# A change to a kernel

A Trainium2 kernel in raw Bass. Each change is traced through the code before it is run; then its result is given, and at the end why.

## The inputs

From the reference program:

~~~python
D_MODEL = 1024
BATCH = 1
SEQ = 512
DEPTH = 2
DEC_BATCH = 8
DEC_SEQ = 8
PAST_LEN = 2048
PAGE_SIZE = 128
N_MIXERS = 2
N_MLA_LAYERS = (DEPTH + N_MIXERS - 1) // N_MIXERS
N_SSM_LAYERS = DEPTH // N_MIXERS
N_HEADS = 16
D_NOPE = 64
D_ROPE = 32
D_V = 64
Q_LORA = 512
KV_LORA = 256
ROPE_THETA = 10000.0
Q_BLOCK = 128
D_IN_MLA = Q_LORA + KV_LORA + D_ROPE
GROUP_SIZE = 16
N_GROUPS = D_MODEL // GROUP_SIZE
STATE_DIM = 64
DT_MIN = 1e-3
DT_MAX = 1e-1
D_FF = 4 * D_MODEL
EPS = 1e-6
kernel_name = "hybrid_mla_s5_decoder_step"
~~~

The reference program's inputs, by name, type and shape:

~~~text
x_prompt: float32 [1, 512, 1024]
x_sample: float32 [8, 8, 1024]
cache_ckv: float32 [1, 160, 128, 256]
cache_kpe: float32 [1, 160, 128, 32]
state_ssm_re: float32 [1, 8, 64, 64]
state_ssm_im: float32 [1, 8, 64, 64]
page_table: int32 [8, 16]
norm_mix: float32 [2, 1024]
norm_mlp: float32 [2, 1024]
norm_final: float32 [1024]
mla_w_in: float32 [1, 1024, 800]
mla_q_norm: float32 [1, 512]
mla_kv_norm: float32 [1, 256]
mla_w_q_up: float32 [1, 512, 1536]
mla_w_kv_up: float32 [1, 256, 2048]
mla_w_o: float32 [1, 1024, 1024]
ssm_a_re: float32 [1, 64, 64]
ssm_a_im: float32 [1, 64, 64]
ssm_log_dt: float32 [1, 64]
ssm_b_re: float32 [1, 64, 64, 16]
ssm_b_im: float32 [1, 64, 64, 16]
ssm_c_re: float32 [1, 64, 16, 64]
ssm_c_im: float32 [1, 64, 16, 64]
ssm_d: float32 [1, 1024]
ssm_w_glu: float32 [1, 1024, 2048]
mlp_w1: float32 [2, 1024, 4096]
mlp_w2: float32 [2, 4096, 1024]
~~~

## The kernel

This version passes the check below. Parts that the changes do not touch are left out, as marked.

~~~python
from contextlib import ExitStack
import math
import concourse.bass as bass
from concourse import mybir
from concourse.alu_op_type import AluOpType as ALU
F32 = mybir.dt.float32
F32R = mybir.dt.float32r
BF16 = mybir.dt.bfloat16
I32 = mybir.dt.int32
ACT = mybir.ActivationFunctionType
AX = mybir.AxisListType
ds = bass.ds
P = 128
D = 1024
KT = D // P
SEQ, DEC_B, DEC_Q = 512, 8, 8
NS = DEC_B * DEC_Q
N = SEQ + NS
HALF = N // 2
HEADS, NOPE, ROPE, DV = 16, 64, 32, 64
QL_D, KV_D = 512, 256
HD = NOPE + ROPE
SCALE = HD ** -0.5
PAIRS = HEADS // 2
BLK = SEQ // P
PAGES, PAGE = 16, 128
PAST = PAGES * PAGE
FF = 4 * D
EPS = 1e-6
NEG = -1e30
GROUPS, GS, ST = 64, 16, 64
GP = GROUPS // 2
T = 8
NC = N // T
PC = SEQ // T
SPAN = 8
SPANS = PC // SPAN
QC = 4
RAW = 4
CUT = 2
HI, LO = 0, 1
PASSES = ((HI, (HI, LO)), (LO, (HI,)))
V_MIX, V_MLP, V_FIN, V_Q, V_KV, V_D = 0, 16, 32, 40, 44, 46
VROWS = 54
LOW_SPLIT = 4
AHEAD = 2
CREDIT = 1
class Tally:
    def __init__(self, sem):
        self.sem, self.n, self.i, self.stride, self.k = sem, 0, None, 0, 0
    def add(self, k=1):
        if self.i is None:
            self.n += k
        else:
            self.k += k
    def now(self, back=0):
        if self.i is None:
            return self.n - back
        return self.i * self.stride + (self.n + self.k - back)
    def enter(self, i, stride):
        self.i, self.stride, self.k = i, stride, 0
    def leave(self, count):
        assert self.k == self.stride, (self.k, self.stride)
        self.n += count * self.stride
        self.i = None
def build(nc, I, O):
    ctx = ExitStack()
    with ctx:
        def sb(name, shape, dt=F32):
            return ctx.enter_context(nc.sbuf_tensor(name, shape, dt))
        def sem(name):
            return ctx.enter_context(nc.semaphore(name))
        def sb_with_parts(name, shape, parts_shape, parts_dt):
            base = (nc.sbuf_base + 31) // 32 * 32
            whole = sb(name, shape)
            return whole, nc.alloc_sbuf_tensor_at(name + "_parts", parts_shape, parts_dt, offset=base)
        arena, zR = sb_with_parts("arena", [P, 18432], [P, FF // P // 2, 2, N], F32R)
        side, hR = sb_with_parts("side", [P, 2 * KT * N], [P, KT, 2, N], F32R)
        xT = sb("xT", [P, KT, N])
        hT = sb("hT", [P, KT, N])
# ... lines 81 to 93 left out
        kpR = sb("kpR", [P, N])
        acc = sb("acc", [P, N])
        rstd = sb("rstd", [P, N])
        tmpa = sb("tmpa", [P, 2, N])
        a8 = sb("a8", [P, 3, GP])
        stat = sb("stat", [P, 36])
        ptab = sb("ptab", [1, DEC_B * PAGES], I32)
        offset = [0]
        def view(n):
            offset[0] += n
            assert offset[0] <= 18432, offset[0]
            return arena[:, offset[0] - n:offset[0]]
        in_arena = view
        ckvT = view(2 * N).rearrange("p (r n) -> p r n", r=2)
        QL = view(2 * 1024).rearrange("p (r n) -> p r n", r=2)
        QPE = view(1024)
        OLT = view(2 * 1024).rearrange("p (r b n) -> p r b n", r=2, b=DEC_B)
        CN = view(2048).rearrange("p (b n) -> p b n", b=DEC_B)
        KP = view(2 * PAGES * ROPE).rearrange("p (a g n) -> p a g n", a=2, g=PAGES)
# ... lines 113 to 116 left out
        V = view(BLK * P).rearrange("p (t n) -> p t n", t=BLK)
# ... lines 118 to 120 left out
        probs_area = view(2 * SEQ)
        probs = [probs_area[:, 0:SEQ], probs_area[:, SEQ:2 * SEQ], side[:, 8192:8192 + SEQ]]
        probT = view(2 * SEQ).rearrange("p (a t n) -> p a t n", a=2, t=BLK)
        offset[0] = mark
        SW = PAST + DEC_Q
        S = view(2 * SW).rearrange("p (a n) -> p a n", a=2)
        PT = view(PAST).rearrange("p (g n) -> p g n", g=PAGES)
        PTN = view(P)
# ... lines 129 to 131 left out
        OLn = view(256)
        pages = side[:, 0:8192].rearrange("p (a g n) -> p a g n", a=2, g=PAGES)
        QPz = side[:, 8192:8192 + 2 * 4 * P].rearrange("p (a i n) -> p a i n", a=2, i=4)
        kpeN = sq[:, 0, 0:NS]
        kpeNat = sq[:, 1, 0:(BLK + 1) * ROPE].rearrange("p (t n) -> p t n", n=ROPE)
        ckvNat = tmpa[:, :, 0:512].rearrange("p a (t n) -> p a t n", t=2)
        wkvf = side[:, 0:PAGES * 256].rearrange("p (r n) -> p r n", r=2)
        hid = sq
        scaled = kpR[:, :]
        ynat = side[:, 0:(BLK + 1) * D].rearrange("p (t n) -> p t n", n=D)
        gained = hT[:, 0:2, :]
        flat_h = hT.rearrange("p k n -> p (k n)")
        nat = flat_h[:, 0:30 * P].rearrange("p (a n) -> p a n", a=30)
        v0e = flat_h[:, 30 * P:30 * P + N]
        vrow = flat_h[:, 30 * P + N:31 * P + N]
        xnat = arena[:, 2 * N:2 * N + (BLK + 1) * D].rearrange("p (t n) -> p t n", n=D)
        bbD = OLT.rearrange("p r b n -> p (r b n)")[:, 0:2 * QC * 2 * GS].rearrange("p (a q i) -> p a q i", a=2, q=QC)
        flat_c = CN.rearrange("p b n -> p (b n)")
        PW = flat_c[:, 0:20 * GP].rearrange("p (a q) -> p a q", a=20)
        bb = flat_c[:, 20 * GP:20 * GP + 2 * GP * GS].rearrange("p (a q i) -> p a q i", a=2, q=GP)
        Cp = KP.rearrange("p a g n -> p (a g n)").rearrange("p (a q i) -> p a q i", a=2, q=GP)
        Bn = probT.rearrange("p a t n -> p (a t n)").rearrange("p (a q i) -> p a q i", a=2, q=GP)
        Cn = probs_area.rearrange("p (a t n) -> p a t n", a=2, t=8)
        flat_y = yblk.rearrange("p a t n -> p (a t n)")
        tm = flat_y.rearrange("p (a n) -> p a n", a=4)
        bstc = flat_y[:, 0:2 * QC * P].rearrange("p (a q n) -> p a q n", a=2, q=QC)
        Y = flat_y[:, 2 * QC * P:4 * QC * P].rearrange("p (a q n) -> p a q n", a=2, q=QC)
        tp = side[:, 4096:4096 + 4 * QC * 9 * GS].rearrange("p (a n) -> p a n", a=4)
        CA = side[:, 6400:6400 + 2 * QC * 9 * GS].rearrange("p (a q k o) -> p a q k o", a=2, q=QC, k=9)
        kdc = side[:, 7552:7552 + QC * P].rearrange("p (q n) -> p q n", q=QC)
        offset[0] = 0
        view = in_arena
        U = view(GROUPS * NC).rearrange("p (g c) -> p g c", g=GROUPS)
        Z = view(NC * 2 * GP).rearrange("p (c a q) -> p c a q", a=2, q=GP)
        XF = view((DEC_B + 1) * 2 * GP).rearrange("p (c a q) -> p c a q", a=2, q=GP)
        BC = view(2 * GP * P).rearrange("p (a q n) -> p a q n", a=2, q=GP)
        MI = side[:, 0:8192].rearrange("p (g n) -> p g n", g=GROUPS)
        E = side[:, 8192:8192 + 2 * SPAN * GP].rearrange("p (a j q) -> p a j q", a=2, q=GP)
        h0n = yblk[:, 0, 0:4, :]
        XG = tmpa[:, 0, :].rearrange("p (a c q) -> p a c q", a=2, q=GP)
        bank01 = ctx.enter_context(nc.psum_tensor("bank01", [P, 2, 512], F32))
        bank23 = ctx.enter_context(nc.psum_tensor("bank23", [P, 2, 512], F32))
        bank45 = ctx.enter_context(nc.psum_tensor("bank45", [P, 2, 512], F32))
        bank67 = ctx.enter_context(nc.psum_tensor("bank67", [P, 2, 512], F32))
        bank6, bank7 = bank67[:, 0, :], bank67[:, 1, :]
        pair = [bank01, bank23]
        in_banks = [bank01, bank23, bank67]
        score_banks = [bank01[:, 0, :], bank01[:, 1, :], bank6[:, :]]
        BSTD = nc.dram_tensor("s5_in_to_state", (P, 2, GP, P), F32, kind="Internal").ap()
        CSD = nc.dram_tensor("s5_state_to_out", (P, 2, GP, P), F32, kind="Internal").ap()
        KD = nc.dram_tensor("s5_lag_kernels", (GROUPS, GS, P), F32, kind="Internal").ap()
        HDR = nc.dram_tensor("s5_input", (D, T, NC), F32, kind="Internal").ap()
# ... lines 184 to 238 left out
        powers_ready, bb_made, bbD_sb = sem("powers_ready"), sem("bb_made"), sem("bbD_sb")
        y_made, yt_done, yt_sb, ca_made, kd_done, kd_sb = (sem("y_made"), sem("yt_done"), sem("yt_sb"),
                                                           sem("ca_made"), sem("kd_done"), sem("kd_sb"))
        bs_out, cs_out, kd_out = sem("bs_out"), sem("cs_out"), sem("kd_out")
        hd_out, u_in, mi_zero, mi_in, bst_in, cs_in, h0_in = (
            [sem("hd_out0"), sem("hd_out1")], [sem("u_in0"), sem("u_in1")], sem("mi_zero"), sem("mi_in"), sem("bst_in"), sem("cs_in"),
# ... lines 245 to 254 left out
        B_A = 0
        B_B = B_A + 7
        B_MLP = [B_B + 8, B_B + 8 + 64 + 16]
        B_GLU = B_MLP[0] + 64
        B_END = B_MLP[1] + 64
        T_X, T_A = 0, 8
        T_B = T_A + 7
        T_MLP = [T_B + 8, T_B + 8 + 48 + 16]
        T_GLU = T_MLP[0] + 48
        T_OUT = T_MLP[1] + 48
        R_A, R_B, R_MLP, R_GLU, R_END = 0, 8, [16, 32], 24, 40
        Q_CKV, Q_CQ, Q_MLP0, Q_MIX1, Q_MLP1, Q_FIN, Q_END = 0, 2, 6, 14, 22, 30, 38
        H_CKV, H_MIX1 = 0, 2
        IN_COL = [4, 5, 0, 1, 2, 3]
        def loads(n, raw):
            extra = 32 if raw == 6 % RAW else 0
            if isinstance(n, int):
                return 16 * (n // RAW + 1) + (extra if n >= 6 else 0)
            return n * (16 // RAW) + (16 - (16 // RAW) * raw + extra)
        def halves(t):
            return t.rearrange("p (a n) -> p a n", a=2)
        def row(t, m):
            if isinstance(m, int):
                return t[:, m, :]
            return t[:, ds(m, 1), :].rearrange("p o n -> p (o n)")
        def part_of(t, m, which):
            if isinstance(m, int):
                return t[:, m, which, :]
            return t[:, ds(m, 1), which, :].rearrange("p o n -> p (o n)")
        w_in = I["mla_w_in"][0].rearrange("(k p) n -> p k n", p=P)
        w_qup = I["mla_w_q_up"][0].rearrange("(k p) n -> p k n", p=P)
# ... lines 286 to 290 left out
        def col(w, k0, m):
            return w[:, k0:k0 + 8, m * P:(m + 1) * P] if isinstance(m, int) else w[:, k0:k0 + 8, ds(m * P, P)]
        def apart(eng):
            eng.sem_inc(waited, 1)
        def low_part(n0, k):
            by_pool, by_vector = {R_A: (None, 0), R_B: (0, 8), R_MLP[0]: (None, 12), R_GLU: (4, 20), R_MLP[1]: (None, 24)}[n0]
            if by_pool is None:
                return h_lo_v, by_vector + k + 1
            return (h_lo, by_pool + k + 1) if k < LOW_SPLIT else (h_lo_v, by_vector + k - LOW_SPLIT + 1)
        def physical(eng, i, par, g):
            at = i * (2 * PAGES) + (par * PAGES + g)
            return eng.value_load(ptab[0:1, at:at + 1] if isinstance(at, int) else ptab[0:1, ds(at, 1)],
                                  min_val=0, max_val=I["cache_ckv"].shape[1] - 1)
        UNITS = [(h, blk) for blk in range(BLK) for h in range(2)]
        def before(u, ring):
            return max(u - ring + 1, 0)
        block = ctx.enter_context(nc.Block())
        @block.sync
        def _(sp):
            def load_block(n, src, slot=None):
                slot = n % RAW if slot is None else slot
                sp.wait_ge(w_hi, n - RAW + 1)
                sp.wait_ge(w_lo, n - RAW + 1)
                if not isinstance(n, int):
                    apart(sp)
                sp.dma_start(wraw[:, slot, :, :], src).then_inc(w_loaded[slot], 16)
            for s in (bs_out, cs_out, kd_out):
                sp.sem_inc(s, CREDIT)
            sp.dma_start(xnat[0:NS, BLK, :], I["x_sample"].rearrange("b q n -> (b q) n")).then_inc(smp_in, 16)
# ... lines 320 to 345 left out
            def pair_weights(p):
                for h in range(2):
                    sp.dma_start(wq[:, :, h, 0:HD], w_qup[:, :, ds(p * (2 * HD) + h * HD, HD)]).then_inc(hw_in, 16)
                for r in range(2):
                    for c in range(2):
                        sp.dma_start(wkv[:, r, c, :, :],
                                     w_kvup[:, r, ds(p * (2 * P), 2 * P)].rearrange("p (h c n) -> p c h n", h=2, c=2)
                                     [:, c]).then_inc(hw_in, 16)
            def chunk_out(c):
                sp.wait_ge(ca_made, c * 2 + 2 + CREDIT)
                if not isinstance(c, int):
                    apart(sp)
                for a in range(2):
                    sp.dma_start(CSD[:, a, ds(c * QC, QC), :],
                                 CA[:, a, :, 1:9, :].rearrange("p q k o -> p q (k o)")).then_inc(cs_out, 16)
                sp.wait_ge(yt_sb, c + 1 + CREDIT)
                if not isinstance(c, int):
                    apart(sp)
                sp.dma_start(BSTD[:, :, ds(c * QC, QC), :], bstc[:, :, :, :]).then_inc(bs_out, 16)
                sp.wait_ge(kd_sb, c + 1 + CREDIT)
                if not isinstance(c, int):
                    apart(sp)
                sp.dma_start(KD.rearrange("(q a) i n -> (a i) q n", a=2)[:, ds(c * QC, QC), :],
                             kdc[0:2 * GS, :, :]).then_inc(kd_out, 16)
            pair_weights(0)
            with sp.Fori(0, PAIRS - 1) as p:
                sp.wait_ge(uk_done, p + 1 + CREDIT)
                apart(sp)
                pair_weights(p + 1)
                chunk_out(p)
            for m in range(RAW):
                load_block(B_B + m, col(w_o, 0, m))
            sp.wait_ge(tab_in, 16)
            sp.wait_ge(blk_done, B_B)
            def load_pages(i, par):
                for c in range(4):
                    if not isinstance(i, int):
                        sp.wait_ge(quarter_used, i * 8 + (4 * par + c - 7))
                        apart(sp)
                    for g in range(4 * c, 4 * c + 4):
                        sp.dma_start(pages[:, par, g, :],
                                     I["cache_ckv"][0][ds(physical(sp, i, par, g), 1)].rearrange("o p n -> (o p) n"))\
                            .then_inc(page_in[par][c], 16)
            load_pages(0, 0)
            chunk_out(PAIRS - 1)
            sp.wait_ge(bs_out, 16 * PAIRS + CREDIT)
            sp.wait_ge(cs_out, 32 * PAIRS + CREDIT)
            sp.wait_ge(kd_out, 16 * PAIRS + CREDIT)
            load_pages(0, 1)
            with sp.Fori(1, DEC_B // 2) as i:
# ... lines 396 to 401 left out
            def load_mlp(i):
                for half in range(2):
                    n0 = B_MLP[i] + 32 * half
                    with sp.Fori(0, 4) as it:
                        for s in range(4):
                            load_block(it * 4 + (n0 + s), w_up[i][:, :, ds(it * (4 * P) + (16 * half + s) * P, P)],
                                       (n0 + s) % RAW)
                    n0 += 16
                    with sp.Fori(0, 4) as it:
                        for s in range(4):
                            k0 = 16 * half + 8 * (s % 2)
                            load_block(it * 4 + (n0 + s), w_down[i][:, k0:k0 + 8, ds(it * (2 * P) + (s // 2) * P, P)],
                                       (n0 + s) % RAW)
            load_mlp(0)
# ... lines 416 to 423 left out
            for part in range(2):
# ... lines 425 to 427 left out
                for r in range(T):
                    sp.dma_start(U[GS * r:GS * r + GS, gs, :],
                                 HDR[rows, T - 1 - r, :].rearrange("(g i) c -> i g c", i=GS)).then_inc(u_in[part], 16)
            sp.wait_ge(xs_done, 11)
            sp.dma_start(BC[:, :, :, :], CSD[:, :, :, :]).then_inc(cs_in, 16)
            with sp.Fori(1, 4) as it:
                for s in range(4):
                    load_block(it * 4 + (B_GLU + s), w_glu[:, :, ds(it * (2 * P) + (s // 2) * P + (1 - s % 2) * D, P)],
                               (B_GLU + s) % RAW)
            load_mlp(1)
# ... lines 438 to 446 left out
        def _(pool):
# ... lines 448 to 455 left out
            pool.wait_ge(s5_in, 16 * 4)
            wide = [P, GP, GS]
            f = lambda a: PW[:, 18 + a, :].unsqueeze(2).to_broadcast(wide)
            tw = lambda j: tm[:, j, :].rearrange("p (q i) -> p q i", i=GS)
# ... lines 460 to 464 left out
            def rest_of(n0, dst):
                for k in range(LOW_SPLIT):
                    pool.wait_ge(h_hi, n0 + k + 1)
                    pool.tensor_tensor(dst[:, k, LO, :], hT[:, k, :], dst[:, k, HI, :].bitcast(F32), ALU.subtract)\
                        .then_inc(h_lo, 1)
# ... lines 470 to 476 left out
                def chunk_product(n, out, b_re, b_im):
                    shape = [P, QC, n, GS]
                    pw = lambda a: PW[:, 9 * a:9 * a + n, ds(p * QC, QC)].rearrange("p k q -> p q k")\
                        .unsqueeze(3).to_broadcast(shape)
                    tv = lambda j: tp[:, j, 0:QC * n * GS].rearrange("p (z a b) -> p z a b", a=n, b=GS)
                    b = [t.unsqueeze(2).to_broadcast(shape) for t in (b_re, b_im)]
                    for j, (x, y) in enumerate(((0, 0), (1, 1), (0, 1), (1, 0))):
                        pool.tensor_tensor(tv(j), pw(x), b[y], ALU.mult).then_inc(pstep, 1)
                    return [tp[:, j, 0:QC * n * GS] for j in range(4)]
# ... lines 486 to 505 left out
            def load_keys(i, par):
                for g in range(PAGES):
                    pool.dma_start(KP[:, par, g, :],
                                   I["cache_kpe"][0][ds(physical(pool, i, par, g), 1)].rearrange("o p n -> (o p) n"))\
                        .then_inc(keys_in[par], 16)
# ... lines 511 to 516 left out
            def fix_queries(b, par):
                pool.tensor_copy(QLb[:, par, :, :], QL[:, :, b * P:(b + 1) * P] if isinstance(b, int) else
                                 QL[:, :, ds(b * P, P)]).then_inc(qb_ready, 1)
            for par in range(2):
                fix_queries(par, par)
# ... lines 522 to 538 left out
            def rest_of_hidden(i):
                for half in range(2):
                    z0 = 32 * i + 16 * half
                    with pool.Fori(0, 8) as it:
                        for s in range(2):
                            pool.wait_ge(z_hi, it * 2 + (z0 + s + 1))
                            apart(pool)
                            m = it * 2 + s
                            pool.tensor_tensor(part_of(zR, m, LO), hid[:, s, :], part_of(zR, m, HI).bitcast(F32),
                                               ALU.subtract).then_inc(z_lo, 1)
# ... lines 549 to 551 left out
            pool.wait_ge(mi_zero, 1)
            pool.wait_ge(kd_out, 16 * PAIRS + CREDIT)
            for r in range(T):
                s = T - 1 - r
                pool.dma_start(MI[GS * r:GS * r + GS, :, GS * s:P],
                               KD.rearrange("g i n -> i g n")[:, :, 0:P - GS * s]).then_inc(mi_in, 16)
            for k in range(KT):
                pool.wait_ge(h_ready, H_MIX1 + k + 1)
                pool.dma_start(HDR[k * P:(k + 1) * P].rearrange("p s c -> p (s c)"), hT[:, k, :]).then_inc(hd_out[k // 4], 16)
            pool.wait_ge(f_sb, 2)
            for a, part in enumerate(("re", "im")):
                pool.dma_start(O[f"sample_ssm_{part}"][0].rearrange("b g p -> (b g p)")
                               .rearrange("(t m n) -> m t n", m=P, n=P),
                               tmpa[:, 1, a * 256:a * 256 + 256].rearrange("p (t n) -> p t n", t=2)).then_inc(out_sem, 16)
                pool.dma_start(O[f"prompt_ssm_{part}"][0, 0].rearrange("g p -> (g p)").rearrange("(q n) -> q n", n=P),
                               sq[0:GP, 0, a * P:a * P + P]).then_inc(out_sem, 16)
# ... lines 568 to 572 left out
        def _(pe):
            for s in (t_done, pv_done, sc_done, dt_done, ov_done, olt_done, uk_done, yt_done, kd_done):
                pe.sem_inc(s, CREDIT)
            def transpose(out, in_, rows=None):
                k = in_.shape[0]
                b = in_.base_partition()
                return pe.transpose(out, in_, ident[b:b + k, b:b + k])
# ... lines 580 to 586 left out
            def turn_tile(k):
                pe.wait_ge(x_in[k // 4], 16)
                if k >= 2:
                    pe.wait_ge(tile_free, k - 1)
                for j in range(BLK):
                    ins = transpose(bank67[:, k % 2, j * P:(j + 1) * P], xnat[:, j, k * P:(k + 1) * P])
                ins.then_inc(tile_done, 1)
# ... lines 594 to 612 left out
            def turn_c(a):
                for t in range(8):
                    ins = transpose(bank45[0:ST, t // 4, (t % 4) * P:(t % 4 + 1) * P], Cn[:, a, t, :])
                ins.then_inc(c_done, 1)
            def tokens_to_rows(c0, done):
                for j in range(BLK):
                    pe.matmul(bank45[:, 0, j * P:(j + 1) * P], stat[:, c0 + j:c0 + j + 1].to_broadcast([P, P]), ident[:, :],
                              start=True, stop=True)
                pe.matmul(bank45[:, 1, 0:NS], stat[:, c0 + BLK:c0 + BLK + 1].to_broadcast([P, P]), ident[:, 0:NS],
                          start=True, stop=True).then_inc(done, 1)
            def turn_powers():
                pe.wait_ge(powers_ready, 1)
                for a in range(20):
                    ins = transpose(bank45[:, a // 16, (a % 16) * GP:(a % 16) * GP + GP], nat[0:GP, 3 + a, :])
                ins.then_inc(pw_done, 1)
            def sum_squares(n, q_end, src=acc):
                pe.wait_ge(sq_used, q_end)
                for a in range(2):
                    ins = pe.matmul(bank45[:, a, 0:HALF], ones[:, :], src[:, a * HALF:(a + 1) * HALF],
                                    start=True, stop=True)
                ins.then_inc(ss_done, 1)
# ... lines 634 to 685 left out
            def unit_scores(p, u):
                h, blk = UNITS[u]
                pe.wait_ge(p_sb, p * 8 + (before(u, 3) + CREDIT))
                n = (blk + 1) * P
                bank = score_banks[u % 3]
                pe.matmul(bank[:, 0:n], qT[0:HD, h, blk * P:(blk + 1) * P], kT[0:HD, h, 0:n],
                          start=True, stop=False)
                pe.matmul(bank[:, blk * P:n], ident16[:, :], cmask16[:, :], start=False, stop=True).then_inc(s_done, 1)
            def unit_turn(p, u):
                h, blk = UNITS[u]
                pe.wait_ge(p_sb, p * 8 + (u + 1 + CREDIT))
                for t in range(blk + 1):
                    ins = transpose(bank23[:, u % 2, t * P:(t + 1) * P], probs[u % 3][:, t * P:(t + 1) * P])
                ins.then_inc(t_done, 1)
            def pair_values(p, u):
                blk = UNITS[u][1]
                pe.wait_ge(pt_sb, p * 8 + (u + 2))
                for t in range(blk + 1):
                    for h in range(2):
                        ins = pe.matmul(bank45[64 * h:64 * h + 64, 0, blk * P:(blk + 1) * P],
                                        V[:, t, 64 * h:64 * h + 64], probT[:, h, t, :],
                                        start=(t == 0), stop=(t == blk))
                ins.then_inc(pv_done, 2)
            def chunk_turn(p):
                pe.wait_ge(y_made, p * 2 + 2 + CREDIT)
                pe.wait_ge(ql_sb, p * 4 + 4 + CREDIT)
                for a, bank in enumerate((bank45[:, 1, :], bank7)):
                    for q in range(QC):
                        ins = transpose(bank[:, q * P:(q + 1) * P], Y[:, a, q, :])
                ins.then_inc(yt_done, 1)
            def chunk_lags(p):
                pe.wait_ge(yt_sb, p + 1 + CREDIT)
                pe.wait_ge(ca_made, p * 2 + 2 + CREDIT)
                pe.wait_ge(bbD_sb, p * 2 + 3)
                for q in range(QC):
                    for a in range(2):
                        ins = pe.matmul(bank7[0:2 * GS, q * P:(q + 1) * P],
                                        bbD[:, a, q, :],
                                        CA[:, a, q, 0:8, :].rearrange("p k o -> p (k o)"),
                                        start=(a == 0), stop=(a == 1))
                ins.then_inc(kd_done, 1)
            with pe.Fori(0, PAIRS) as p:
                pe.wait_ge(hw_in, p * 96 + 96)
                pe.wait_ge(hw_swap, p * 2 + 2)
                for h in range(2):
                    for a in range(2):
                        for k in range(4):
                            ins = pe.matmul(pair[h][:, a, 0:HALF], wq[:, k, h, :], cqT[:, k, a * HALF:(a + 1) * HALF],
                                            start=(k == 0), stop=(k == 3))
                    ins.then_inc(q_done, 1)
                pe.wait_ge(h_ready, H_CKV + 2)
                pe.wait_ge(o_sb, p * 2 + CREDIT)
                for r in range(2):
                    ins = pe.matmul(bank45[:, 0, :], wkv[:, r, 0, :, :].rearrange("p h n -> p (h n)"), ckvT[:, r, 0:SEQ],
                                    start=(r == 0), stop=(r == 1))
                ins.then_inc(k_done, 1)
                pe.wait_ge(yt_sb, p + CREDIT)
                for t in range(BLK):
# ... lines 744 to 753 left out
                pe.wait_ge(ql_sb, p * 4 + CREDIT)
                pe.wait_ge(kd_sb, p + CREDIT)
                for h in range(2):
                    for r in range(2):
                        ins = pe.matmul(bank7[:, (2 * h + r) * NS:(2 * h + r + 1) * NS], ukT[0:NOPE, 2 * h + r, :],
                                        qT[0:NOPE, h, SEQ:N], start=True, stop=True)
                ins.then_inc(ql_done, 1)
# ... lines 761 to 795 left out
            def group_scores(b, par, g):
# ... lines 797 to 803 left out
                for r in range(2):
# ... lines 805 to 808 left out
                    else:
                        rhs = ckvT[:, r, ds(new + SEQ, DEC_Q)]
                    pe.matmul(bank, QLb[:, par, r, :], rhs, start=(r == 0), stop=False)
                if g < 8:
# ... lines 813 to 820 left out
            def scores(b, par):
                pe.wait_ge(qb_ready, b + 1)
                pe.wait_ge(qp_ready, b * 4 + 4)
                turn_pages(b, par, 0)
                pe.wait_ge(olt_sb, b + (CREDIT - 1) if not isinstance(b, int) else max(b - 1, 0) + CREDIT)
                for g in range(9):
                    if g + 1 < 8:
                        turn_pages(b, par, g + 1)
                    group_scores(b, par, g)
# ... lines 830 to 859 left out
            for j in range(BLK):
# ... lines 861 to 864 left out
                transpose(pair[j % 2][:, 0, 256:256 + ROPE], kpR[64:96, j * P:(j + 1) * P]).then_inc(nat_done, 1)
            pe.wait_ge(kd_sb, PAIRS + CREDIT)
            pe.wait_ge(nat_sb, 4)
            transpose(pair[0][0:NS, 0, 0:ROPE], kpR[64:96, SEQ:N]).then_inc(nat_done, 1)
# ... lines 869 to 908 left out
                    def down(it):
                        for s in range(4):
                            if s % 2 == 0:
                                pe.wait_ge(tile_free, it * 2 + (t0 + s // 2 - 1))
                            pe.wait_ge(z_lo, z0 + 8 * (s % 2) + 8 + CREDIT)
                            pe.wait_ge(z_hi, z0 + 8 * (s % 2) + 8)
                            block_mm(it * 4 + (n0 + s), pair[(t0 + s // 2) % 2],
                                     lambda k, xp, c=s % 2: zR[:, 8 * c + k, xp, :],
                                     s % 2 == 0, s % 2 == 1, (n0 + s) % CUT)
                            if (i, half) == (1, 1) and s % 2 == 0 and 2 * it + s // 2 >= 1:
                                tokens_down(2 * it + s // 2 - 1)
# ... lines 920 to 925 left out
            def tokens_down(t):
                pe.wait_ge(fin_x, t + 1)
                if t >= 2:
                    pe.wait_ge(fin_sb, t - 1)
                for j in range(BLK):
                    transpose(bank45[:, t % 2, j * P:(j + 1) * P], gained[:, t % 2, j * P:(j + 1) * P])
                transpose([bank6, bank7][t % 2][0:NS, 0:P], gained[:, t % 2, SEQ:N]).then_inc(fin_t, 1)
            mlp(0)
            sum_squares(3, Q_MLP1)
# ... lines 935 to 976 left out
            def outputs_by_channel(k):
                pe.wait_ge(yc_sb, k + 1)
                if k >= 1:
                    pe.wait_ge(yb_sb, k)
                for t in range(T):
                    ins = transpose(bank45[:, t // 4, (t % 4) * NC:(t % 4 + 1) * NC], yblk[0:NC, k % 2, t, :])
                ins.then_inc(yb_done, 1)
# ... lines 984 to 1013 left out
        def _(act):
            for s in (sig_ready, o_sb, p_exp, sc_sb, dt_sb, yt_sb):
                act.sem_inc(s, CREDIT)
            def copy(out, in_, scale=1.0):
                return act.activation(out, in_, ACT.Copy, scale=scale)
            def root(n):
                act.wait_ge(var_ready, n + 1)
                act.activation(rstd[:, :], rstd[:, :], ACT.Sqrt).then_inc(rstd_ready, 1)
            def cut_scaled(m, v):
                act.activation(hR[:, m, HI, :], xT[:, m, :], ACT.Identity, scale=vecs[:, v + m:v + m + 1])\
                    .then_inc(h_hi, 1)
# ... lines 1025 to 1049 left out
            def square_tokens(t):
                rows = P if t < BLK else NS
                act.activation(xnat[0:rows, t, :], xnat[0:rows, t, :], ACT.Square,
                               accum_out=stat[0:rows, t:t + 1]).then_inc(ssx_ready, 1)
            def c_turned(a):
                act.wait_ge(c_done, a + 1)
                for half in range(2):
                    ins = copy(Cp[64 * half:64 * half + 64, a, :, :].rearrange("p (b q) o -> p b q o", b=2),
                               bank45[0:ST, :, :].rearrange("p b (q h o) -> p h b q o", h=2, o=GS)[:, half],
                               1.0 if a == 0 else -1.0)
                ins.then_inc(c_sb, 1)
            def cut_block(n, raw=None, place=None):
                raw = n % RAW if raw is None else raw
                place = n % CUT if place is None else place
                q = n // RAW if isinstance(n, int) else None
                act.wait_ge(w_loaded[raw], loads(n, raw))
                if not (isinstance(n, int) and n < CUT):
                    act.wait_ge(blk_done, n - CUT + 1)
                act.activation(wR[:, place, HI, :, :], wraw[:, raw, :, :], ACT.Copy).then_inc(w_hi, 1)
            def cut_tokens(dst, ready, r0):
                for k in range(KT):
                    act.wait_ge(ready, r0 + k + 1 if r0 is not None else 1)
                    act.activation(dst[:, k, HI, :], hT[:, k, :], ACT.Copy).then_inc(h_hi, 1)
# ... lines 1073 to 1115 left out
            def unit_exp(p, u):
                n = (UNITS[u][1] + 1) * P
                act.wait_ge(nm_ready, p * 8 + (u + 1))
                act.activation(score_banks[u % 3][:, 0:n], score_banks[u % 3][:, 0:n], ACT.Exp,
                               bias=stat[:, u % 3:u % 3 + 1],
                               accum_out=stat[:, 3 + u % 3:4 + u % 3]).then_inc(p_exp, 1)
            def unit_turned(p, u):
                blk = UNITS[u][1]
                act.wait_ge(t_done, p * 8 + (u + 1 + CREDIT))
                act.wait_ge(pv_done, p * 8 + (u // 2 * 2 + CREDIT))
                copy(probT[:, u % 2, 0:blk + 1, :].rearrange("p t n -> p (t n)"), bank23[:, u % 2, 0:(blk + 1) * P])\
                    .then_inc(pt_sb, 1)
            def heads_out(p):
                act.wait_ge(pv_done, p * 8 + 8 + CREDIT)
                copy(hT[:, ds(p, 1), 0:SEQ].rearrange("p o n -> p (o n)"), bank45[:, 0, :]).then_inc(o_sb, 2)
            def chunk_turned(p):
                act.wait_ge(yt_done, p + 1 + CREDIT)
                act.wait_ge(bs_out, p * 16 + CREDIT)
                for a, bank in enumerate((bank45[:, 1, :], bank7)):
                    ins = copy(bstc[:, a].rearrange("p q n -> p (q n)"), bank)
                ins.then_inc(yt_sb, 1)
                act.wait_ge(kd_done, p + CREDIT)
                for half in range(2):
                    rows = slice(64 * half, 64 * half + 64)
                    copy(bbD[rows, :, :, GS * half:GS * half + GS], bb[rows, :, ds(p * QC, QC), :]).then_inc(bbD_sb, 1)
            with act.Fori(0, PAIRS) as p:
                act.wait_ge(k_done, p + 1)
# ... lines 1143 to 1164 left out
            def pages_turned(b, par, g):
                act.wait_ge(ct_done, b * 8 + (g + 1))
                act.wait_ge(sc_done, b * 9 + max(g - 1, 0) + CREDIT)
                copy(cT[:, g % 2, :, :].rearrange("p r n -> p (r n)"), bank01[:, g % 2, :]).then_inc(ct_sb, 1)
            def scores(b, par):
                for g in range(9):
                    if g == 0:
                        pages_turned(b, par, 0)
                        act.wait_ge(dt_done, b * 5 - 5 + CREDIT if not isinstance(b, int) else
                                    max(b - 1, 0) * 5 + CREDIT)
                    if g + 1 < 8:
                        pages_turned(b, par, g + 1)
                    n = DEC_Q if g == 8 else 256
                    act.wait_ge(sc_done, b * 9 + (g + 1) + CREDIT)
                    copy(S[:, par, g * 256:g * 256 + n], bank45[:, g % 2, 0:n]).then_inc(sc_sb, 1)
            def softmax(b, par):
                act.wait_ge(dm_ready, b + 1)
                act.activation(S[:, par, :], S[:, par, :], ACT.Exp, bias=stat[:, 24 + par:25 + par],
                               accum_out=stat[:, 26 + par:27 + par]).then_inc(d_exp, 1)
            def values(b, par):
                act.wait_ge(ov_done, b + CREDIT)
                for j in range(5):
                    act.wait_ge(dt_done, b * 5 + (j + 1) + CREDIT)
                    bank = [bank6, bank7][j % 2]
                    if j < 4:
                        copy(PT[:, 4 * j:4 * j + 4, :].rearrange("p g n -> p (g n)"), bank[:, :]).then_inc(dt_sb, 1)
                    else:
                        copy(PTN[0:DEC_Q, :], bank[0:DEC_Q, 0:P]).then_inc(dt_sb, 1)
# ... lines 1193 to 1250 left out
            def tokens_down(t):
                act.wait_ge(fin_t, t + 1)
                copy(ynat[:, 0:BLK, t * P:(t + 1) * P], bank45[:, t % 2, :].rearrange("p (t n) -> p t n", t=BLK))
                copy(ynat[0:NS, BLK, t * P:(t + 1) * P], [bank6, bank7][t % 2][0:NS, 0:P]).then_inc(fin_sb, 1)
            act.wait_ge(out_sem, 16 * 5)
            cut_tokens(zR, os_sb, None)
# ... lines 1257 to 1271 left out
            def chunk_outputs(k):
                act.wait_ge(yc_done, k + 1)
                if k >= 2:
                    act.wait_ge(yb_done, k - 1)
                for half in range(2):
                    ins = copy(yblk[0:NC, k % 2, :, :].rearrange("p t (q a o) -> p a q t o", a=2, o=GS)[:, half],
                               pair[k % 2][0:NC, half, :].rearrange("p (q t o) -> p q t o", q=4, o=GS))
                ins.then_inc(yc_sb, 1)
            chunk_outputs(0)
            act.wait_ge(f_done, 1)
            copy(tmpa[:, 1, 0:512], bank7[:, :]).then_inc(f_sb, 1)
            copy(sq[0:GP, 0, 0:2 * P], bank6[0:GP, 0:2 * P]).then_inc(f_sb, 1)
            for k in range(KT):
# ... lines 1285 to 1291 left out
            for m in range(KT):
                cut_block(B_GLU + 2 * m + 1)
                act.wait_ge(blk_done, B_GLU + 2 * m + 1)
                if m >= 2:
                    act.wait_ge(x_new, m - 1)
                act.activation(halves(tmpa[:, m % 2, :]), pair[T_GLU % 2][:, :, 0:HALF], ACT.Sigmoid)\
                    .then_inc(sig_ready, 1)
                cut_block(B_GLU + 2 * m + 2)
# ... lines 1300 to 1314 left out
        def _(dve):
            for s in (ql_sb, olt_sb, z_ready, p_sb, kd_sb):
                dve.sem_inc(s, CREDIT)
            step = Tally(dstep)
            def own(ins):
                step.add()
                return ins.then_inc(dstep, 1)
            def settle():
                dve.wait_ge(dstep, step.now())
            tt = dve.tensor_tensor
            def clear_acc():
                own(dve.memset(acc[:, :], 0.0))
                settle()
            def add_square(n, place):
                dve.wait_ge(sq_ready, n + 1)
                dve.wait_ge(sq_used, n)
                tt(acc[:, :], acc[:, :], sq[:, place, :], ALU.add).then_inc(sq_used, 1)
            def norm(n, width, tiles, src, dst, v, by_token=False):
                dve.wait_ge(ss_done, n + 1)
# ... lines 1334 to 1345 left out
            def inverse(n):
                dve.wait_ge(ss_done, n + 1)
                own(dve.tensor_scalar(halves(rstd[:, :]), bank45[:, :, 0:HALF], 1.0 / D, EPS, ALU.mult, ALU.add))
                settle()
                own(dve.reciprocal(rstd[:, :], rstd[:, :]))
                settle()
            def rest_of(n0, dst):
                for k in range(LOW_SPLIT, KT):
                    dve.wait_ge(h_hi, n0 + k + 1)
                    tt(dst[:, k, LO, :], hT[:, k, :], dst[:, k, HI, :].bitcast(F32), ALU.subtract).then_inc(h_lo_v, 1)
            def rest_scaled(n0, k, v):
                dve.wait_ge(h_hi, n0 + k + 1)
                dve.scalar_tensor_tensor(out=hR[:, k, LO, :], in0=xT[:, k, :], scalar=vecs[:, v + k:v + k + 1],
                                         in1=hR[:, k, HI, :].bitcast(F32), op0=ALU.mult, op1=ALU.subtract)\
                    .then_inc(h_lo_v, 1)
            def cut_rest(n, raw=None, place=None):
                raw = n % RAW if raw is None else raw
                place = n % CUT if place is None else place
                dve.wait_ge(w_hi, n + 1)
                tt(wR[:, place, LO, :, :], wraw[:, raw, :, :], wR[:, place, HI, :, :].bitcast(F32), ALU.subtract)\
                    .then_inc(w_lo, 1)
            dve.memset(stat[:, 0:BLK + 1], 0.0).then_inc(r0_stat, 1)
            nt = lambda a: nat[0:GP, a, :]
            ar, ai, dtr, th, er, sn, sh, t1, t2 = (nt(0), nt(1), nt(23), nt(24), nt(25), nt(26), nt(27), nt(28), nt(29))
            pr, pi = (lambda k: nt(3 + k)), (lambda k: nt(12 + k))
            dve.wait_ge(aprep, 1)
            dt_ = nat[0:GP, 2, 2:4].unsqueeze(2).to_broadcast([GP, 2, ST])
            two = lambda a: a.rearrange("p (a n) -> p a n", a=2)
            own(tt(two(dtr), two(ar), dt_, ALU.mult))
            own(tt(two(th), two(ai), dt_, ALU.mult))
            settle()
            magic = 1.5 * 2.0 ** 23
            own(dve.tensor_scalar(t1, th, 1.0 / (2 * math.pi), magic, ALU.mult, ALU.add))
            settle()
            own(dve.tensor_scalar(t1, t1, -magic, None, ALU.add))
            settle()
            c1, c2 = 6.28125, 2029.0 / 2 ** 20
            for part in (c1, c2, 2 * math.pi - c1 - c2):
                own(dve.scalar_tensor_tensor(out=th, in0=t1, scalar=-part, in1=th, op0=ALU.mult, op1=ALU.add))
                settle()
            lim = 3.1415925
            dve.tensor_scalar(th, th, lim, -lim, ALU.min, ALU.max).then_inc(dprep, 1)
            clear_acc()
            dve.wait_ge(vec_sb, 1)
            for k in range(KT):
                rest_scaled(R_A, k, V_MIX)
                if k == 2:
# ... lines 1393 to 1461 left out
            def latent_rstd(n, width):
                dve.wait_ge(ss_done, n + 1)
                own(dve.scalar_tensor_tensor(out=halves(rstd[:, :]), in0=bank45[:, :, 0:HALF], scalar=1.0 / width,
                                             in1=halves(v0e), op0=ALU.mult, op1=ALU.add))
                settle()
                dve.reciprocal(rstd[:, :], rstd[:, :]).then_inc(var_ready, 1)
# ... lines 1468 to 1480 left out
            bank = in_banks[6 % 3]
            own(tt(halves(tmpa[64:96, 0, :]), bank[64:96, :, 0:HALF], halves(ropek[64:96, :]), ALU.mult))
            tt(halves(tmpa[64:96, 1, :]), bank[96:128, :, 0:HALF], halves(ropek[96:128, :]), ALU.mult)\
                .then_inc(tile_free, 1)
            settle()
            dve.wait_ge(tile_free, T_B)
            own(tt(kpR[64:96, :], tmpa[64:96, 0, :], tmpa[64:96, 1, :], ALU.add))
            settle()
            for h in range(2):
# ... lines 1490 to 1500 left out
            def unit_max(p, u):
                n = (UNITS[u][1] + 1) * P
                dve.wait_ge(s_done, p * 8 + (u + 1))
                dve.wait_ge(p_exp, p * 8 + (before(u, 3) + CREDIT))
                dve.tensor_reduce(stat[:, u % 3:u % 3 + 1], score_banks[u % 3][:, 0:n], AX.X, ALU.max, negate=True)\
                    .then_inc(nm_ready, 1)
            def unit_scale(p, u):
                n = (UNITS[u][1] + 1) * P
                dve.wait_ge(p_exp, p * 8 + (u + 1 + CREDIT))
                dve.wait_ge(t_done, p * 8 + (before(u, 3) + CREDIT))
                c = u % 3
                own(dve.reciprocal(stat[:, 32 + c:33 + c], stat[:, 3 + c:4 + c]))
                settle()
                dve.tensor_scalar(probs[c][:, 0:n], score_banks[c][:, 0:n], stat[:, 32 + c:33 + c], None, ALU.mult)\
                    .then_inc(p_sb, 1)
            with dve.Fori(0, PAIRS) as p:
                step.enter(p, 4 + 8)
                for h in range(2):
                    dve.wait_ge(q_done, p * 2 + (h + 1))
                    dve.scalar_tensor_tensor(out=halves(qT[0:NOPE, h, :]), in0=pair[h][0:NOPE, :, 0:HALF], scalar=SCALE,
                                             in1=halves(rstd[0:NOPE, :]), op0=ALU.mult, op1=ALU.mult).then_inc(qn_sb, 1)
                    own(tt(halves(tmpa[64:96, 0, :]), pair[h][64:96, :, 0:HALF], halves(ropeq[64:96, :]), ALU.mult))
                    own(tt(halves(tmpa[64:96, 1, :]), pair[h][96:128, :, 0:HALF], halves(ropeq[96:128, :]), ALU.mult))
                    settle()
                    tt(qT[64:96, h, :], tmpa[64:96, 0, :], tmpa[64:96, 1, :], ALU.add).then_inc(qr_sb, 1)
                    dve.wait_ge(qr_sb, p * 2 + (h + 1))
                dve.wait_ge(v_done, p + 1)
                dve.tensor_copy(V[:, :, :].rearrange("p t n -> p (t n)"), bank45[:, 1, :]).then_inc(v_sb, 1)
                for h in range(2):
                    dve.tensor_copy(QPE[0:ROPE, :].rearrange("p (t h) -> p t h", h=HEADS)[:, :, ds(p * 2 + h, 1)],
                                    qT[64:96, h, SEQ:N].unsqueeze(2)).then_inc(ql_sb, 1)
                dve.wait_ge(ql_done, p + 1)
                for h in range(2):
                    dve.tensor_copy(QL[:, :, :].rearrange("p r (t h) -> p r t h", h=HEADS)[:, :, :, ds(p * 2 + h, 1)],
                                    bank7[:, 2 * h * NS:(2 * h + 2) * NS].rearrange("p (r t o) -> p r t o", r=2, o=1))\
                        .then_inc(ql_sb, 1)
                unit_max(p, 0)
                unit_max(p, 1)
                for u in range(8):
                    unit_scale(p, u)
                    if u + 2 < 8:
                        unit_max(p, u + 2)
                dve.wait_ge(kd_done, p + 1 + CREDIT)
                dve.wait_ge(kd_out, p * 16 + CREDIT)
                dve.tensor_copy(kdc[0:2 * GS, :, :].rearrange("p q n -> p (q n)"), bank7[0:2 * GS, :]).then_inc(kd_sb, 1)
                step.leave(PAIRS)
            dve.wait_ge(s_done, 8 * PAIRS)
            dve.wait_ge(t_done, 8 * PAIRS + CREDIT)
            own(dve.memset(QPz[:, :, :, :], 0.0))
            dve.wait_ge(ql_sb, 4 * PAIRS + CREDIT)
            settle()
            def fix_queries(b, par):
                if not (isinstance(b, int) and b < 2):
                    dve.wait_ge(sc_done, b * 9 - 9 + CREDIT)
                for i in range(4):
                    dve.tensor_copy(QPz[ROPE * i:ROPE * i + ROPE, par, i, :],
                                    QPE[0:ROPE, b * P:(b + 1) * P] if isinstance(b, int) else
                                    QPE[0:ROPE, ds(b * P, P)]).then_inc(qp_ready, 1)
            for par in range(2):
                fix_queries(par, par)
            def keys_turned(b, par, j):
                dve.wait_ge(ct_done, b * 8 + (2 * j + 1))
                dve.wait_ge(sc_done, b * 9 + max(2 * j - 2, 0) + CREDIT)
                dve.tensor_copy(kpT[:, j % 2, :], bank23[:, j % 2, 0:P]).then_inc(kp_sb, 1)
            def scores(b, par):
                keys_turned(b, par, 0)
                for g in range(9):
                    if g % 2 == 1 and g + 1 < 8:
                        keys_turned(b, par, (g + 1) // 2)
                    n = DEC_Q if g == 8 else 256
                    dve.wait_ge(sc_sb, b * 9 + (g + 1) + CREDIT)
                    dve.tensor_reduce(stat[:, 6 + 9 * par + g:7 + 9 * par + g], S[:, par, g * 256:g * 256 + n],
                                      AX.X, ALU.max).then_inc(gm_done, 1)
                dve.wait_ge(gm_done, b * 9 + 9)
                dve.tensor_reduce(stat[:, 24 + par:25 + par], stat[:, 6 + 9 * par:15 + 9 * par], AX.X, ALU.max,
                                  negate=True).then_inc(dm_ready, 1)
            def values(b, par):
                dve.wait_ge(d_exp, b + 1)
                dve.reciprocal(stat[:, 28 + par:29 + par], stat[:, 26 + par:27 + par]).then_inc(rl_ready, 1)
                dve.wait_ge(rl_ready, b + 1)
                dve.wait_ge(ov_done, b + 1 + CREDIT)
                dve.wait_ge(olt_done, b + CREDIT)
                dve.tensor_scalar(OLn[:, :], bank23[:, 0, 0:256], stat[:, 28 + par:29 + par], None, ALU.mult)\
                    .then_inc(ol_sb, 1)
                dve.wait_ge(olt_done, b + 1 + CREDIT)
                out = OLT[:, :, b, :] if isinstance(b, int) else OLT[:, :, ds(b, 1), :].rearrange("p r o n -> p r (o n)")
                dve.tensor_copy(out, bank23[:, 1, 0:256].rearrange("p (r n) -> p r n", r=2)).then_inc(olt_sb, 1)
            cut_rest(B_B)
# ... lines 1589 to 1599 left out
            def residual(m, j):
                x = row(xT, m)
                tt(halves(x), halves(x), pair[j][:, :, 0:HALF], ALU.add).then_inc(tile_free, 1)
            def residual_scaled(m, j, k):
                x = row(xT, m)
                tt(halves(scaled), pair[j][:, :, 0:HALF], halves(rstd[:, :]), ALU.mult).then_inc(part_add, 1)
                dve.wait_ge(part_add, k + 1)
                tt(x, x, scaled, ALU.add).then_inc(tile_free, 1)
            def mlp(i):
                for half in range(2):
                    n0, t0, z0 = B_MLP[i] + 32 * half, T_MLP[i] + 24 * half, 32 * i + 16 * half
                    with dve.Fori(0, 4) as it:
                        for s in range(4):
# ... lines 1613 to 1615 left out
                            dve.wait_ge(z_lo, it * 4 + max(z0 + s - 1, 0) + CREDIT)
                            tt(hid[:, s % 2, :], tmpa[:, s % 2, :], tmpa[:, s % 2, :], ALU.mult).then_inc(z_ready, 1)
                    n0, t0 = n0 + 16, t0 + 16
                    q0 = (Q_MIX1, Q_FIN)[i]
# ... lines 1620 to 1623 left out
                    def down(it):
                        for j in range(2):
                            for c in range(2):
                                n = it * 4 + (n0 + 2 * j + c)
                                if isinstance(n, int) and n + 1 == B_END:
                                    continue
                                cut_rest(n + 1, (n0 + 2 * j + c + 1) % RAW, (n0 + 2 * j + c + 1) % CUT)
                            dve.wait_ge(blk_done, it * 4 + (n0 + 2 * j + 2))
                            residual_scaled(it * 2 + j, (t0 + j) % 2, it * 2 + (16 * i + 8 * half + j))
                            if half == 1:
                                add_square(it * 2 + (q0 + j), j)
# ... lines 1635 to 1717 left out
            M = DEC_B + 1
# ... lines 1719 to 1766 left out
_INS = ["x_prompt", "x_sample", "cache_ckv", "cache_kpe", "state_ssm_re", "state_ssm_im", "page_table",
# ... lines 1768 to 1770 left out
_OUTS = [("y_prompt", (1, SEQ, D)), ("y_sample", (DEC_B, DEC_Q, D)),
# ... lines 1772 to 1775 left out
def constants():
    import numpy as np
    half = ROPE // 2
    pos = np.concatenate([np.arange(SEQ), PAST + np.tile(np.arange(DEC_Q), DEC_B)]).astype(np.float32)
# ... lines 1780 to 1791 left out
def kernel(**inputs):
# ... lines 1793 to 1796 left out
    arrays, ins, outs = {}, {}, {}
    for name, a in [(n, inputs[n]) for n in _INS] + list(constants().items()):
        a = np.ascontiguousarray(a)
        arrays[f"in_{name}"] = a
        ins[name] = nc.dram_tensor(f"in_{name}", a.shape, mybir.dt.from_np(a.dtype), kind="ExternalInput").ap()
    for name, shape in _OUTS:
        outs[name] = nc.dram_tensor(f"out_{name}", shape, F32, kind="ExternalOutput").ap()
# ... lines 1804 to 1807 left out
~~~

## The check

Each version is built for the chip and then run in the instruction-level simulator with its race detector on. The run must end, and the outputs must be finite and agree with the reference within bounds. A version can fail by a data race, a semaphore race, a deadlock, NaN or inf, wrong values, a read of memory that it has not written, or a refusal by the build. The simulator fills memory that was never written with NaN and refuses most reads of bytes that still belong to an earlier tile.

## Change 1, to the kernel above

~~~diff
--- before.py
+++ after.py
@@ -1368,6 +1368,8 @@
             nt = lambda a: nat[0:GP, a, :]
             ar, ai, dtr, th, er, sn, sh, t1, t2 = (nt(0), nt(1), nt(23), nt(24), nt(25), nt(26), nt(27), nt(28), nt(29))
             pr, pi = (lambda k: nt(3 + k)), (lambda k: nt(12 + k))
+            own(dve.tensor_tensor_scan(acc[:, 0:64], tmpa[:, 0, 0:64], tmpa[:, 1, 0:64], 0.0, ALU.mult, ALU.add))
+            settle()
             dve.wait_ge(aprep, 1)
             dt_ = nat[0:GP, 2, 2:4].unsqueeze(2).to_broadcast([GP, 2, ST])
             two = lambda a: a.rearrange("p (a n) -> p a n", a=2)
~~~

### Trace

1. The diff has one hunk, in the VectorE program. After the lambdas `pr, pi` and before `dve.wait_ge(aprep, 1)` it adds `own(dve.tensor_tensor_scan(acc[:, 0:64], tmpa[:, 0, 0:64], tmpa[:, 1, 0:64], 0.0, ALU.mult, ALU.add))` and `settle()`. Touched: `acc` columns 0..63 (write), both halves of `tmpa` columns 0..63 (read), and semaphore `dstep` (+1 and one wait). No PSUM bank, DMA or loop is touched.

2. Operand legality. `tmpa` is `sb("tmpa", [P, 2, N])`, with N = 576, in F32. Each input is 128 x 64 fp32, and so is the output. All three tensors start at partition 0 in SBUF, so the two SBUF inputs share a start quadrant and the Trainium skill's cross-quadrant hang clause is not met. The initial value is the immediate 0.0. Free sizes are equal, 64 each. Nothing here gives the build a reason to refuse.

3. Does the extra `dstep` increment upset a later count? `own` calls `step.add()` before `then_inc(dstep, 1)`, with `step.i` None, so `step.n` goes from 0 to 1. The increment brings the semaphore to 1, and `settle()` waits for `step.now()` = 1. The following two `own(tt(...))` bring the tally to 3 and their `settle()` waits for 3, matching three increments. Before the pair loop, `step.n` is larger by 1. `step.enter(p, 4 + 8)` leaves `n` alone, and `now()` is `i * 12 + n + k`, so every trip shifts by that same 1. The loop adds per head 2 tally steps, 4 in all, and `unit_scale` adds 8, still 12. `leave(PAIRS)` adds 96. The count stays consistent.

4. Does the write to `acc` collide with anything? The next printed user of `acc` is `clear_acc()`, after `.then_inc(dprep, 1)`: `dve.memset(acc[:, :], 0.0)` on the same engine. The scan has completed by then, because `settle()` waits on its own increment. `sum_squares` on TensorE reads `acc` only behind `pe.wait_ge(sq_used, q_end)`, and `sq_used` is incremented by `add_square`, later on VectorE. The write is ordered, and the memset wipes whatever the scan leaves.

5. Who writes `tmpa[:, 0, 0:64]` and `tmpa[:, 1, 0:64]` before the scan? In the VectorE program, the instructions ahead of it are the `sem_inc` credits and `dve.memset(stat[:, 0:BLK + 1], 0.0)`. The helper definitions between them issue nothing. The memset covers `stat`, a separate tensor, so VectorE has given `tmpa` no bytes.

6. Could another engine have filled it? Printed writers of `tmpa`: VectorE's rope products into partitions 64..95 after the input projection; the pair loop's rope products; ScalarE's `copy(tmpa[:, 1, 0:512], bank7[:, :])` after `f_done`; ScalarE's sigmoid into `tmpa[:, m % 2, :]` in the gated layer. All belong to later stages. `ckvNat` and `XG` alias `tmpa` and also serve late stages. Early users of `tmpa` in left-out lines cannot be excluded.

7. Would such an unseen early writer rescue the read? VectorE executes no wait at all before the scan: `aprep`, the first cross-engine wait, comes after it. A DMA or another engine's write would therefore have no ordering edge to this read, and the change could become a race instead. On the printed writers there is simply none, and the storage is never-written memory, filled with NaN.

8. Does aliasing supply initialized bytes? `arena` and `side` are doubled by `_parts` tensors at their own offsets, while `tmpa` is an ordinary `sb` allocation. Nothing printed places another name over it. The read covers 2 x 64 x 4 = 512 bytes on each of 128 partitions, all unwritten.

9. Is the NaN harmless because `acc` is cleared? As arithmetic, yes: step 4 shows the memset replaces it, so outputs would stay finite. The check, however, also fails a version for reading memory it has not written, and that happens at this very instruction. A NaN in `acc` is only the consequence of that read.

10. Weighing: operands, tally and `acc` ordering close. The unwritten read of `tmpa` is unconditional, occurs near the start of the VectorE stream, and depends on no schedule. A race is possible only if a left-out line writes `tmpa` or accesses `acc` early. The NaN on the way ranks behind the read that produces it. The forecast is a failure by a read of never-written memory.

Verdict before the run: it reads memory that it has not written, or goes out of bounds (chance of passing: 5 in 100).

### Result

The version read memory that it had not written, or went out of bounds.

~~~text
RuntimeError: Attempt to read data for sbuf tensor tmpa (id: 28) accessed memory that's uninitialized
~~~

## Trying a fix

Steps 5 and 10 found this fault: the message's `tmpa` (id: 28) is the tensor behind both scan inputs, columns 0..63 of each half. The repair can supply those bytes on VectorE, completed before the scan; a `memset` counted in `dstep` and a `settle()` do so.

~~~diff
--- before.py
+++ after.py
@@ -1369,4 +1369,6 @@
             ar, ai, dtr, th, er, sn, sh, t1, t2 = (nt(0), nt(1), nt(23), nt(24), nt(25), nt(26), nt(27), nt(28), nt(29))
             pr, pi = (lambda k: nt(3 + k)), (lambda k: nt(12 + k))
+            own(dve.memset(tmpa[:, :, 0:64], 0.0))
+            settle()
             own(dve.tensor_tensor_scan(acc[:, 0:64], tmpa[:, 0, 0:64], tmpa[:, 1, 0:64], 0.0, ALU.mult, ALU.add))
             settle()
~~~

The `memset` writes exactly the 2 x 64 columns on all 128 partitions that the scan reads, and `settle()` waits for `dstep` 1 before the scan raises it to 2. Later tallies shift by 2 consistently; the pair loop's stride stays 12. `clear_acc()` still wipes the zeros in `acc`. The remaining risk is an early access to `tmpa` or `acc` by another engine in a left-out line, unordered with these instructions; the printed users of `tmpa` are all later, so a pass is likely. Chance of passing: 88 in 100.

The patched version passed the check.

The pass confirms the cause: with the 2 x 64 columns of `tmpa` set to 0.0 first, the scan's read is accepted, and no race or later fault shows. The patch removes the unwritten read, and its `settle()` is needed between the write and the read on one engine. It gives up no part of the change, but the scan now works on zeros and its result is still discarded, so by the printed code the patch changes no output and only quiets the check. The patched version was not run on a chip.

## Why change 1 failed

The rule comes from the check: a VectorE read of bytes that were never written fails, even when the result is dropped. Before the change, the first VectorE instructions on `nat` stood behind `dve.wait_ge(aprep, 1)`, and nothing printed read `tmpa` that early.

On a chip the scan would take leftover bytes. Its result lands in `acc`, which `clear_acc()` sets to 0.0 before the next printed use, so by the printed code only the checker objects; this is not run.

The trace in hindsight. Steps 5, 7 and 9 decided it, and they hold.

Step 8 is false where it says "Nothing printed places another name over it": `ckvNat` and `XG` are both views of `tmpa`, as step 6 itself noted. Neither has a printed write before the scan, so the finding stands.

Step 6 left early writers in left-out lines open. The result settles that at least some of the bytes were uninitialized when they were read. The patched version then wrote the same columns early and passed with the race detector on, so no early access that conflicts with that write showed.

To carry over. When an instruction is added, above all near the start of an engine's program, find for each of its inputs the write that comes before it and what orders the two. A result that is later overwritten does not excuse an unwritten input under this check.
